# A change to a kernel

A Trainium2 kernel in raw Bass. Each change is traced through the code before it is run; then its result is given, and at the end why.

## The inputs

From the reference program:

~~~python
D_MODEL = 1024
BATCH = 1
SEQ = 256
DEPTH = 2
HEAD_DIM = 64
ROPE_THETA = 10000.0
RMS_EPS = 1e-6
QBLK = 128
NEG_INF = -1e30
GRID_W = 64
NA_HEADS = 8
NA_ROWS = 8
NA_COLS = 16
NA_WIDTH = NA_HEADS * HEAD_DIM
MLA_HEADS = 8
MLA_Q_RANK = 256
MLA_KV_RANK = 128
MLA_NOPE = 64
MLA_ROPE = 32
MLA_V = 64
DIL_PAIRS = ((128, 1), (512, 4), (2048, 16))
DIL_GROUPS = len(DIL_PAIRS)
DIL_HEADS = D_MODEL // HEAD_DIM
D_FF = 4 * D_MODEL
N_EVEN = (DEPTH + 1) // 2
N_ODD = DEPTH // 2
EVEN_IN = 3 * NA_WIDTH + MLA_Q_RANK + MLA_KV_RANK + MLA_ROPE
EVEN_MIX = NA_WIDTH + MLA_HEADS * MLA_V
ODD_IN = DIL_GROUPS * 3 * DIL_HEADS * HEAD_DIM
ODD_MIX = DIL_HEADS * HEAD_DIM
N_A = DEPTH // 2
N_B = DEPTH - N_A
MEM_LEN = 256
MEM_HEADS = 4
MEM_HEAD_DIM = D_MODEL // 8
MEM_WIDTH = MEM_HEADS * MEM_HEAD_DIM
CONV_DIM = D_MODEL
CONV_WIDTH = 3
FOX_HEADS = 8
FOX_HEAD_DIM = D_MODEL // FOX_HEADS
FOX_WIDTH = FOX_HEADS * FOX_HEAD_DIM
D_FF_2 = ((8 * D_MODEL // 3 + 255) // 256) * 256
def setup_inputs(seed=0):
    out = dict(first_inputs(seed))
    for name, value in second_inputs(seed + 1).items():
        if name != "x":
            out[name + "_2"] = value
    return out
def setup_inputs(seed=0):
    import zlib
    import numpy as np
    out = dict(_drawn_inputs(seed))
    spreads = {}
    factors = {'ev_q_norm': 3.533,
     'ffn_norm_2': 3.611,
     'mem_norm_2': 8.0,
     'kv_norm_2': 8.0,
     'final_norm_2': 2.714}
    for name, (base, spread) in spreads.items():
        noise = np.random.default_rng([zlib.crc32(name.encode()), seed]).standard_normal(out[name].shape)
        drawn = base * np.exp(spread * noise) if base else spread * noise
        out[name] = __import__('jax').numpy.asarray(drawn.astype(out[name].dtype))
    for name, factor in factors.items():
        out[name] = (out[name] * factor).astype(out[name].dtype)
    return out
~~~

## The kernel

This version passes the check below. Parts that the changes do not touch are left out, as marked.

~~~python
from contextlib import ExitStack
import numpy as np
import concourse.bass as bass
from concourse import mybir
F32 = mybir.dt.float32
F32R = mybir.dt.float32r
ALU = mybir.AluOpType
ACT = mybir.ActivationFunctionType
AXIS = mybir.AxisListType
P = 128
S = 256
TT = S // P
D = 1024
KD = D // P
CH = 2048
# ... lines 16 to 23 left out
DIL_W = S + 2 * RUN
FF1, FF2 = 4096, 2816
ROWS, GRID = 4, 64
SLOTS = 6
# ... lines 28 to 47 left out
        self.sem, self.n, self.dyn = sem, 0, 0
# ... lines 49 to 66 left out
class Plan:
    def __init__(self):
        self.stages, self.g, self.u, self.down = [], 0, 0, 0
    def add(self, kind, name, chunks=0, uses=0, **more):
        st = dict(kind=kind, name=name, g=self.g, u=self.u, n=chunks, down=self.down, **more)
        self.g += chunks
        self.u += uses
        self.down += kind == "down"
        self.stages.append(st)
        return st
def make_plan(w):
# ... lines 78 to 84 left out
    def up(name, weight, col, chunks, **more):
        p.add("up", name, chunks, chunks, w=weight, col=col, **more)
    def natural(name, weight, col, blocks, ncols=512, **more):
        p.add("natural", name, 2 * blocks, blocks, w=weight, col=col, blocks=blocks,
              ncols=ncols, **more)
    def down(name, weight, rows, ncols=D, ks=2, after="x", src="h", **more):
        p.add("down", name, rows // (ks * P), 0, w=weight, ncols=ncols, ks=ks,
              after=after, src=src, **more)
    norm("mix0")
    natural("latent", w["ev_w_in"], 1536, 1, ncols=416, dest="latent")
    p.add("mla_in", "mla_in")
    up("na_qk", w["ev_w_in"], 0, 1, post="copy", dest="na_qk", latents=True, times=64 ** -0.5)
    up("na_qk", w["ev_w_in"], 256, 1, post="copy", dest="na_qk", at=512, times=64 ** -0.5)
# ... lines 98 to 106 stand in the diff
    norm("mlp0", rows=False, factor="square")
    mem_steps = [("mem_scale", dict(t=0)), ("mem_scale", dict(t=1)), ("mem_rows", {})] + [
        ("mem_turn", dict(blocks=b, gain=GAINS["mem"])) for b in ((0, 1), (2, 3))]
    done = 0
    for chunks, step in zip((2, 2, 2, 2, 2, 6), mem_steps + [None]):
        up("mlp_up", w["mlp_w1"][0], done * TCOLS, chunks, post="relu2", dest="h", at=done * 512)
        done += chunks
# ... lines 114 to 151 left out
def build_program(nc, a, out):
# ... lines 153 to 168 left out
    stages, G_TOTAL = plan.stages, plan.g
    ctx = ExitStack()
    with ctx:
        def sb(name, shape, dt=F32):
            return ctx.enter_context(nc.sbuf_tensor(name, shape, dt))
        def sem(name):
            return ctx.enter_context(nc.semaphore(name))
# ... lines 176 to 181 left out
        X = sb("X", [P, TT, D])
# ... lines 183 to 190 left out
        PS = ctx.enter_context(nc.psum_tensor("PS", [P, 8, 512], F32))
# ... lines 192 to 196 left out
        def region(at, n):
            return U[:, at:at + n]
        H0 = 0
        XS = region(0, 2 * D).rearrange("p (t n) -> p t n", t=TT)
        R = dict(na_qk=2048, na_v=4096, mla_qn=5120, mla_kn=6656, latent=8192, lat_s=9024,
                 c=9792, mla_v=10560, mla_qT=11584, mla_kT=13632, na_bias=15680,
                 sm=18752, pt=20800, kpe=22848)
        MEM = region(16384, 2 * D).rearrange("p (t n) -> p t n", t=TT)
        MEM_S = region(18432, 2 * D).rearrange("p (t n) -> p t n", t=TT)
# ... lines 206 to 234 left out
        chunk_done = sem("chunk_done")
        tile_done = sem("tile_done")
        acc_read = sem("acc_read")
# ... lines 238 to 240 left out
        x_new = sem("x_new")
# ... lines 242 to 253 left out
        rope_tr = sem("rope_tr")
        rope_kept = sem("rope_kept")
        mla_a = sem("mla_a")
# ... lines 257 to 262 stand in the diff
        fox_masked = sem("fox_masked")
        ck_in = sem("ck_in")
        fox_bias = sem("fox_bias")
        s_score = sem("s_score")
        s_soft = sem("s_soft")
# ... lines 268 to 275 left out
        bias_ready = sem("bias_ready")
# ... lines 277 to 318 left out
        for st in stages:
# ... lines 320 to 372 left out
        for st, after in zip(stages, stages[1:]):
# ... lines 374 to 420 left out
        for n, st in enumerate(stages):
# ... lines 422 to 433 left out
            if st["kind"] == "down":
                st["staged0"] = n_staged
                n_staged += st["n"]
                before = stages[n - 1]
                before["next_down"] = st
                st["hosted"] = before["kind"] == "attend"
                st["after_attend"] = before
                st["each"] = before["kind"] == "glu" or before.get("dest") == "h"
# ... lines 442 to 447 stand in the diff
                if st["kind"] == "attend" and st["a0"] <= n < st["a0"] + len(st["what"]):
                    return st["h0"] + n - st["a0"] + 1
        def raw_count(g, slot):
# ... lines 451 to 453 left out
        def down_src(st, j):
            if st["src"] == "c":
# ... lines 456 to 471 left out
        def _(sp):
            for t in range(TT):
                sp.dma_start(X[:, t, :], a["x"][0, t * P:(t + 1) * P, :]).then_inc(x_in[t], 16)
            def load(g, slot, src, ks, n):
# ... lines 476 to 480 left out
                sp.dma_start(dst, src).then_inc(raw_full[slot], 16)
# ... lines 482 to 486 left out
            for st in stages:
                g0, n, kind = st["g"], st["n"], st["kind"]
                w_ = st.get("w")
                slots = (g0 % 2, (g0 + 1) % 2)
# ... lines 491 to 540 left out
            for t in range(TT):
                sp.wait_ge(x_new, x_count - 4 + 2 * (t + 1))
# ... lines 543 to 545 left out
        def _(pe):
            mm, tr = nc.tensor.matmul, nc.tensor.transpose
            def chunk_ready(g, h=1):
                pe.wait_ge(w_lo, 2 * g + h + 1)
            def acc_free(u):
                if not isinstance(u, int) or u >= 2:
                    pe.wait_ge(acc_read, u - 1)
# ... lines 553 to 555 left out
            def up_chunk(g, u, slot, pair, xn=XN, first=True, between=None,
# ... lines 557 to 579 left out
                last.then_inc(chunk_done, 1)
# ... lines 581 to 584 left out
            def natural_chunk(g, slot, pair, c, ncols, between=None, at=0):
# ... lines 586 to 597 left out
                last.then_inc(chunk_done, 1)
            def fill_chunk(st, between=None):
# ... lines 600 to 606 left out
                for t in range(TT):
                    for k in range(KD):
                        if between and (t, k) == (0, 3):
                            between()
                        n = slice(k * TCOLS, (k + 1) * TCOLS)
                        last = three(PS[:, 2 * (u % 2) + t, 0:TCOLS],
                                     XM[:, k, 0, t * P:(t + 1) * P], XM[:, k, 1, t * P:(t + 1) * P],
                                     W_hi[:, g % 2, n], W_lo[:, g % 2, n], k == 0, k == KD - 1)
                last.then_inc(chunk_done, 1)
            def down_chunk(st, g, staged, slot, first, final, tiles=range(TT), last_half=True):
# ... lines 617 to 623 stand in the diff
                    for at, (ks, b) in enumerate(order):
                        if by_half and t == tiles[0] and ks and not any(k for k, _ in order[:at]):
                            chunk_ready(g, 1)
                        x = slice(ks * S + t * P, ks * S + (t + 1) * P)
                        lo, hi = b * 512, min(ncols, b * 512 + 512)
                        n = slice(ks * ncols + lo, ks * ncols + hi)
                        last = three(PS[:, 4 + 2 * t + b, 0:hi - lo],
# ... lines 631 to 633 left out
                        if final and ks == ks_n - 1 and (t, b) != (1, 1):
                            last.then_inc(tile_done, 1)
                if last_half:
                    last.then_inc(chunk_done, 1)
# ... lines 638 to 646 left out
            def turn(st):
                for b in range(4):
                    if st["x0"]:
                        pe.wait_ge(x_new, st["x0"] - (1 if b < 2 else 0))
# ... lines 651 to 662 left out
            def scores(u):
                both = [heads[n] for n in units[u]]
                for e in both:
                    for prev in e["score_prev"]:
                        if heads[prev]["bias"]:
                            pe.wait_ge(s_soft, prev + 1)
# ... lines 669 to 720 left out
                last.then_inc(s_pv, 1)
            def open_attention(st):
                pe.wait_ge(acc_read, st["u"] - 1)
# ... lines 724 to 730 stand in the diff
                pe.wait_ge(f_sum, 1)
                for q in range(TT):
                    last = mm(PS[:, 4, q * 8:q * 8 + 8], f_cum[:, q * P:(q + 1) * P], ident[0:8, 0:8],
# ... lines 734 to 739 left out
            def turn_heads(src, bank, hs):
                for h in hs:
                    for t in range(TT):
                        at = (h % 2) * S + t * P
                        last = tr(PS[0:96, bank + h // 2, at:at + P],
                                  region(src + t * 768 + h * 96, 96), ident)
                last.then_inc(mla_t, 1)
# ... lines 747 to 753 left out
            for st in stages:
                g0, u0, n, kind = st["g"], st["u"], st["n"], st["kind"]
                slots, pairs = (g0 % 2, (g0 + 1) % 2), (u0 % 2, (u0 + 1) % 2)
# ... lines 757 to 775 left out
                elif kind in ("up", "glu"):
                    def body(i, ss=(0, 1)):
                        for s in ss:
                            opens = s == 1 and st.get("next_attend")
                            between, at = opens and (lambda: open_attention(opens)), (0, 4)
                            if st["raised"] and starts(i, s - 1 if n > 1 else 0):
                                between, at = (lambda: spread(st)), (1, 0)
                            if s == 1 and sums_in(st, i):
                                between, at = turn_sums, (1, 0)
                            up_chunk(g0 + 2 * i + s, u0 + 2 * i + s, slots[s], pairs[s],
                                     first=s == 0 and (starts(i) or not st["raised"]),
                                     between=between, at=at, by_k=st["led"] and starts(i, s))
                    if n > 1:
                        after_first(pe, n // 2, body, 2 if st.get("sums") else 1)
                    if n % 2:
                        body(n // 2, (0,))
                elif kind == "conv":
                    for c in range(n):
                        up_chunk(g0 + c, u0 + c, (g0 + c) % 2, (u0 + c) % 2, first=c == 0,
                                 between=(lambda: spread(st)) if c == 1 else None, at=(1, 0))
# ... lines 796 to 807 stand in the diff
                                          between, at=1)
                elif kind == "dilated_in":
                    def turn_rope(i, b, q):
# ... lines 811 to 820 left out
                    def body(i, opens=None):
                        for b in range(6):
                            acc_free(u0 + 6 * i + b)
                            for c in range(2):
                                between, at = None, 0
                                if opens and (b, c) == (5, 1):
                                    between = lambda: open_attention(opens)
                                if starts(i) and (b, c) == (0, 1):
                                    between, at = (lambda: spread(st)), 1
# ... lines 830 to 836 left out
                elif kind == "forget":
# ... lines 838 to 845 left out
                    last.then_inc(chunk_done, 1)
                elif kind == "down":
                    if st["hosted"]:
                        early = {"memory0": 2, "fox": 2}.get(st["after_attend"]["name"], 1)
# ... lines 850 to 857 left out
                    if n == 1:
                        if st["name"] == "uq":
                            pe.wait_ge(x_new, st["x0"])
# ... lines 861 to 870 left out
                elif kind == "mla_turn":
                    pe.wait_ge(mla_p, 1)
                    pe.wait_ge(r_kept, 1)
                    lat = region(R["lat_s"], 768)
                    for b in range(3):
                        for t in range(TT):
                            last = tr(PS[:, 4 + b // 2, (b % 2) * S + t * P:(b % 2) * S + (t + 1) * P],
                                      lat[:, t * 384 + b * P:t * 384 + (b + 1) * P], ident)
# ... lines 879 to 887 stand in the diff
                    def accumulators_read():
                        pe.wait_ge(acc_read, u0)
# ... lines 890 to 898 stand in the diff
                                accumulators_read()
                            if u >= us[-2]:
                                down_half(then, 0, u % 2, u == us[-1])
                            values(u)
                    elif st["name"] == "dilated":
                        for u in us:
                            if u + 1 in us:
                                scores(u + 1)
                            else:
                                pe.wait_ge(s_soft, a0 + m)
# ... lines 909 to 932 left out
                    else:
                        transposes(a0)
                        scores(us[3])
                        for u in us:
# ... lines 937 to 942 left out
                            if u == us[-4]:
                                pe.wait_ge(s_soft, units[us[-2]][0] + 1)
# ... lines 945 to 951 left out
        def _(act):
            A = nc.scalar.activation
            def split_hi(g, slot, hs=(0, 1)):
                if not isinstance(g, int) or g >= 2:
                    act.wait_ge(chunk_done, g - 1)
                act.wait_ge(raw_full[slot], raw_count(g, slot))
                for h in hs:
                    A(W_hi[:, slot, halves(h)], W_raw[:, slot, halves(h)],
                      ACT.Copy).then_inc(w_hi, 1)
            def ahead(g, slot):
                if not isinstance(g, int) or g + 1 < G_TOTAL:
                    split_hi(g + 1, 1 - slot)
            def cross(g, u, pair, times=1.0):
                act.wait_ge(chunk_done, g + 1)
                if not isinstance(u, int) or u >= 2:
                    act.wait_ge(acc_read, u - 1)
                A(T0[:, pair, :].rearrange("p (f t) -> p f t", f=2),
                  PS[:, 2 * pair:2 * pair + 2, S:2 * S], ACT.Copy, scale=times).then_inc(cross_out, 1)
            def square(st, t, again=0):
# ... lines 971 to 974 left out
                src, junk = (MEM, MEM_S) if st["kind"] == "mem_scale" else (X, XS)
                for b in range(2):
                    n = slice(b * 512, b * 512 + 512)
                    if st["kind"] != "mem_scale" and st["x0"]:
                        act.wait_ge(x_new, st["x0"] + 4 * again - 3 + 2 * t + b)
# ... lines 980 to 983 left out
            def keep_rows(st):
                act.wait_ge(r_rows, st["n_rows"])
                A(RR[:], PS[:, 4, 0:S], ACT.Copy, scale=st["norm"]["times"]).then_inc(r_kept, 1)
# ... lines 987 to 994 left out
            def stage_early(st):
                for j in range(min(2, st["n"])):
                    stage_hi(st, j, st["g"] + j, (st["g"] + j) % 2, True)
            def stage_hi(st, j, g, slot, early=False):
# ... lines 999 to 1011 left out
                if not early or st["src"] == "c":
                    act.wait_ge(chunk_done, g - 1)
                A(SX[:, slot, 0, 0:st["ks"] * S], down_src(st, j), ACT.Copy).then_inc(st_hi, 1)
            def exps(n):
                e = heads[n]
                act.wait_ge(s_soft, n + 1)
                for t in range(TT):
                    src = e["probs"] if e["bias"] else e["scores"]
                    A(e["probs"][:, e["cols"][t]], src[:, e["cols"][t]], ACT.Exp,
                      bias=e["mx"][:, t:t + 1], scale=-1.0 if e["bias"] else e["scale"],
                      accum_out=e["z"][:, t:t + 1]).then_inc(s_exp, 1)
            def keep_pt(n, parts=None):
                e = heads[n]
                for g in range(e["parts"]) if parts is None else parts:
# ... lines 1026 to 1028 left out
                    A(e["ptile"][g], e["pt"][g], ACT.Copy).then_inc(s_pte, 1)
# ... lines 1030 to 1034 left out
            for st in stages:
                g0, u0, n, kind = st["g"], st["u"], st["n"], st["kind"]
                slots, pairs = (g0 % 2, (g0 + 1) % 2), (u0 % 2, (u0 + 1) % 2)
# ... lines 1038 to 1072 left out
                elif kind in ("up", "conv", "natural"):
                    def body(i, ss=(0, 1)):
                        for s in ss:
                            if st.get("dest") == "na_v" and s == 1:
                                act.wait_ge(mla_t, 4)
# ... lines 1078 to 1085 stand in the diff
                                if st["next_attend"]["name"] == "memory0":
                                    stage_early(st["next_attend"]["next_down"])
                                exps(st["next_attend"]["a0"])
                                exps(st["next_attend"]["a0"] + 1)
# ... lines 1090 to 1095 stand in the diff
                    elif kind == "conv":
                        for i in range(loops):
                            body(i)
# ... lines 1099 to 1105 stand in the diff
                        body(n // 2, (0,))
                elif kind == "glu":
                    def body(i):
                        for s in range(2):
                            if not (st["led"] and starts(i, s)):
                                ahead(g0 + 2 * i + s, slots[s])
                            if s == 0 and sums_in(st, i):
                                act.wait_ge(f_a, 2)
                                A(f_abs, f_abs, ACT.Ln, bias=1.0).then_inc(f_a, 1)
                            if st.get("sums") and isinstance(i, int) and i + s == 1:
                                A(ST[:, 60 + i:61 + i], G[:, 0:1], ACT.Silu)
                            if s == 1:
# ... lines 1118 to 1121 left out
                                A(T3, T1, ACT.Silu).then_inc(silu_out, 1)
                            cross(g0 + 2 * i + s, u0 + 2 * i + s, pairs[s])
                    if st.get("sums"):
                        act.wait_ge(f_v, 1)
                        A(f_abs, f_abs, ACT.Exp, scale=-1.0).then_inc(f_a, 1)
# ... lines 1127 to 1131 left out
                elif kind == "dilated_in":
                    def keep(i, b):
                        act.wait_ge(rope_tr, 4 * i + b + 1)
                        at = i * DIL_SIZE + (DIL0 + (b // 2) * 2048 + (b % 2) * 1024)
                        A(U[:, bass.ds(at, 1024)],
                          PS[:, 4 + 2 * (b % 2):6 + 2 * (b % 2), :].rearrange("p b n -> p (b n)"),
                          ACT.Copy).then_inc(rope_kept, 1)
# ... lines 1139 to 1148 left out
                elif kind == "down":
                    def body(i):
                        for s in range(2):
                            ahead(g0 + 2 * i + s, slots[s])
                            stage_hi(st, 2 * i + s + 2, g0 + 2 * i + s + 2, slots[s])
                    rounds = 0 if st["hosted"] else max(n - 2, 0) // 2
                    repeat(act, rounds, body)
                    for j in range(2 * rounds, n):
                        if j or not st["hosted"]:
                            ahead(g0 + j, (g0 + j) % 2)
                        if j + 2 < n:
                            stage_hi(st, j + 2, g0 + j + 2, (g0 + j) % 2)
                elif kind == "forget":
                    ahead(g0, slots[0])
                    act.wait_ge(chunk_done, g0 + 1)
                    A(f_cum, PS[0:8, 2 * pairs[0], S:2 * S], ACT.Copy).then_inc(f_a, 1)
                elif kind == "mla_in":
                    act.wait_ge(acc_read, st["u"])
                    lat = region(R["latent"], 832)
                    for t in range(TT):
                        A(T1[:, t * 256:(t + 1) * 256], lat[:, t * 416:t * 416 + 256], ACT.Square,
                          accum_out=ST[:, 4 + t:5 + t])
# ... lines 1171 to 1178 stand in the diff
                    def keep_unit(u):
                        for n_ in units[u]:
                            keep_pt(n_)
                    def exps_unit(u):
# ... lines 1183 to 1194 stand in the diff
                            exps_unit(u + 2)
                            if u == us[-4]:
                                stage_early(then)
                            if u == us[-2]:
                                ahead(then["g"], then["g"] % 2)
                    elif st["name"] == "dilated":
                        exps_unit(us[0])
                        act.wait_ge(chunk_done, g0)
# ... lines 1203 to 1234 left out
        def _(dve):
# ... lines 1236 to 1246 left out
            def ahead(g, slot):
                if not isinstance(g, int) or g + 1 < G_TOTAL:
                    split_lo(g + 1, 1 - slot)
# ... lines 1250 to 1272 left out
            def soft(n):
                e = heads[n]
                dve.wait_ge(s_score, e["unit"] + 1)
                if e["probs_back"] is not None:
                    back = heads[e["probs_back"]]
                    dve.wait_ge(s_pt, back["group"][-1])
                sc = e["scores"].rearrange("p (t n) -> p t n", t=2)
                if e["bias"] is None and e["scale"] == 1.0:
                    V.tensor_reduce(e["mx"], sc, AXIS.X, ALU.max, negate=True).then_inc(s_soft, 1)
                    return
                if e["bias"] is None:
                    link(V.tensor_reduce(e["mx"], sc, AXIS.X, ALU.max, negate=True))
# ... lines 1285 to 1292 stand in the diff
                        add = region(R["na_bias"] + (e["h"] * SLOTS + 2 - 2 * t) * GRID, S)
                    elif e["bias"] == "dil":
                        add = const("dil")[:, t * DIL_W:(t + 1) * DIL_W]
                    else:
                        add = region(fox_bias_at[e["h"]] + t * P, cols.stop - cols.start)
                    last = V.tensor_tensor_reduce(
                        out=e["probs"][:, cols], in0=e["scores"][:, cols], in1=add, scale=-e["masked"],
                        scalar=FAR, op0=ALU.add, op1=ALU.min, accum_out=e["mx"][:, t:t + 1])
                last.then_inc(s_soft, 1)
            def normalise(n):
                e = heads[n]
                dve.wait_ge(s_exp, 2 * n + 2)
                link(V.reciprocal(e["rz"], e["z"]))
                for t in range(TT):
                    pr = e["probs"][:, e["cols"][t]]
                    last = V.tensor_scalar(pr, pr, e["rz"][:, t:t + 1], None, ALU.mult)
                last.then_inc(s_norm, 1)
# ... lines 1310 to 1318 left out
            def open_attention(st):
                soft(st["a0"])
                soft(st["a0"] + 1)
                normalise(st["a0"])
                normalise(st["a0"] + 1)
            def rope32(dst, x, t, h, complete=False):
# ... lines 1325 to 1333 left out
                last.then_inc(mla_p, 1) if complete else link(last)
            def scale_latents():
# ... lines 1336 to 1347 left out
                last.then_inc(mla_p, 1)
# ... lines 1349 to 1360 left out
            def window_bias(hs):
                dve.wait_ge(bias_in[hs[0] // 4], 16)
                rows = len(hs) * SLOTS
                view = region(R["na_bias"] + hs[0] * SLOTS * GRID, rows * GRID).rearrange(
                    "p (r n) -> p r n", r=rows)
                V.tensor_tensor(view, view, const("window").unsqueeze(1).to_broadcast([P, rows, GRID]),
                                ALU.add).then_inc(bias_ready, 1)
            def scale_x(st, rstd):
                for t in range(TT):
                    dve.wait_ge(n_rstd, 2 * st["i"] + t + 1)
                    for b in range(2):
                        h = slice(b * 512, b * 512 + 512)
                        V.scalar_tensor_tensor(X[:, t, h], X[:, t, h], rstd(t), GF[:, h],
                                               ALU.mult, ALU.mult).then_inc(x_new, 1)
            dve.wait_ge(first_in, 32)
            for st in stages:
                g0, u0, n, kind = st["g"], st["u"], st["n"], st["kind"]
                slots, pairs = (g0 % 2, (g0 + 1) % 2), (u0 % 2, (u0 + 1) % 2)
# ... lines 1379 to 1390 left out
                elif kind in ("norm", "fill"):
# ... lines 1392 to 1408 left out
                    if st.get("fill"):
                        f = st["fill"]
                        at = RB[f"mem_{f['what']}{f['l']}"]
                        if f["what"] == "k":
                            add_halves(st, region(at + f["c"] * 512, 512), u0, pairs[0]
                                       ).then_inc(acc_read, 1)
                        else:
                            dve.wait_ge(chunk_done, g0 + 1)
                            dst = region(at, 1024).rearrange("p (t n) -> p t n", t=2)
                            V.tensor_copy(dst[:, :, f["c"] * TCOLS:(f["c"] + 1) * TCOLS],
                                          PS[:, 2 * pairs[0]:2 * pairs[0] + 2, 0:TCOLS]
                                          ).then_inc(acc_read, 1)
# ... lines 1421 to 1423 left out
                elif kind == "up":
# ... lines 1425 to 1427 left out
                    def body(i, ss=(0, 1)):
                        for s in ss:
# ... lines 1430 to 1436 left out
                            dve.wait_ge(chunk_done, g + 1)
                            dst = U[:, bass.ds(at + c * 512, 512)]
                            if st["post"] == "copy":
                                add_halves(st, dst, u0 + c, pairs[s]).then_inc(up_sum, 1)
                                if starts(i, s):
                                    dve.wait_ge(r_kept, rows_at)
                                by_rows(dst, st["sum0"] + c + 1).then_inc(acc_read, 1)
                            else:
# ... lines 1445 to 1447 left out
                                add_halves(st, T1, u0 + c, pairs[s]).then_inc(acc_read, 1)
                                dve.wait_ge(acc_read, u0 + c + 1)
# ... lines 1450 to 1455 left out
                elif kind == "glu":
                    def body(i):
                        if not (st["led"] and starts(i)):
                            ahead(g0 + 2 * i, slots[0])
                        dve.wait_ge(chunk_done, g0 + 2 * i + 1)
                        dve.wait_ge(h_done, st["h0"] + i)
                        add_halves(st, T1, u0 + 2 * i, pairs[0]).then_inc(acc_read, 1)
# ... lines 1463 to 1469 left out
                        dve.wait_ge(acc_read, u0 + 2 * i + 1)
# ... lines 1471 to 1478 left out
                        dve.wait_ge(chunk_done, g0 + 2 * i + 2)
                        add_halves(st, T2, u0 + 2 * i + 1, pairs[1]).then_inc(acc_read, 1)
                        if sums_in(st, i):
                            dve.wait_ge(f_turn, 1)
                            V.tensor_copy(ST[:, 32:48], PS[:, 4, 0:16]).then_inc(f_col, 1)
                        dve.wait_ge(acc_read, u0 + 2 * i + 2)
                        dve.wait_ge(silu_out, st["silu0"] + i + 1)
                        V.tensor_tensor(U[:, bass.ds(H0 + i * 512, 512)], T3, T2,
                                        ALU.mult).then_inc(h_done, 1)
                    after_first(dve, n // 2, body, 6 if st.get("sums") else 1)
                elif kind == "natural":
# ... lines 1490 to 1499 stand in the diff
                        at = dest_at[st["dest"]] + b * 1024
                        for t in range(1 if st.get("next_attend") else TT):
# ... lines 1502 to 1507 stand in the diff
                    def wide(table, t, lo, hi):
                        return table[:, t * 64 + lo:t * 64 + hi].unsqueeze(1).to_broadcast([P, 8, hi - lo])
                    def scale_tables():
# ... lines 1511 to 1524 left out
                    def body(i, opens=None):
                        for b in range(6):
# ... lines 1527 to 1533 left out
                            dve.wait_ge(chunk_done, g0 + 12 * i + 2 * b + 2)
                            p = (u0 + b) % 2
                            if b >= 4 and i:
# ... lines 1537 to 1544 left out
                                last.then_inc(acc_read, 1)
                                continue
                            if b >= 4:
# ... lines 1548 to 1552 left out
                                last.then_inc(acc_read, 1)
# ... lines 1554 to 1565 left out
                            last.then_inc(acc_read, 1)
# ... lines 1567 to 1569 left out
                elif kind == "conv":
                    for c in range(4):
                        for part in range(3):
# ... lines 1573 to 1580 left out
                            add_halves(st, dst, u0 + j, (u0 + j) % 2).then_inc(up_sum, 1)
# ... lines 1582 to 1584 left out
                            by_rows(dst, st["sum0"] + j + 1).then_inc(acc_read, 1)
                elif kind == "down":
# ... lines 1587 to 1598 left out
                    done = 3 * st["down"]
                    for t in range(TT):
                        y = PS[:, 4 + 2 * t:6 + 2 * t, :].rearrange("p b n -> p (b n)")
                        if st["after"] == "x":
                            for b in range(2):
                                if (t, b) != (1, 1):
                                    dve.wait_ge(tile_done, done + 2 * t + b + 1)
                                else:
                                    dve.wait_ge(chunk_done, g0 + n)
                                h = slice(b * 512, b * 512 + 512)
                                if t == 0 and g0 + n < G_TOTAL:
                                    split_lo(g0 + n, (g0 + n) % 2, (b,))
                                if st.get("factor"):
                                    dve.wait_ge(n_factor, st["n_factors"])
                                V.scalar_tensor_tensor(X[:, t, h], y[:, h],
# ... lines 1614 to 1627 stand in the diff
                            V.tensor_copy(region(R["mla_v"] + t * 512, 512)
# ... lines 1629 to 1636 stand in the diff
                        for t in range(TT):
                            kn = region(R["mla_kn"] + t * 768, 768).rearrange("p (h d) -> p h d", h=8)
                            last = V.tensor_copy(kn[:, :, 64:96], KPE[:, t * 32:(t + 1) * 32]
                                                 .unsqueeze(1).to_broadcast([P, 8, 32]))
                        last.then_inc(mla_p, 1)
                elif kind == "mla_turn":
                    dve.wait_ge(mla_t, 1)
                    for b in range(3):
                        col = GAINS["q_norm"] + b if b < 2 else GAINS["ckv_norm"]
                        V.tensor_scalar(region(R["c"] + b * S, S),
# ... lines 1647 to 1659 stand in the diff
                    dve.wait_ge(f_a, 1)
                    V.tensor_tensor(f_z, PS[0:8, 2 * pairs[0], 0:S], f_cum, ALU.add).then_inc(acc_read, 1)
                    dve.wait_ge(acc_read, u0 + 1)
                    link(V.tensor_tensor(f_z, f_z, RR[0:8, :], ALU.mult))
                    link(V.tensor_scalar(f_z, f_z, G[0:8, GAINS["b_f"]:GAINS["b_f"] + 1], None, ALU.add))
                    V.tensor_scalar(f_min, f_z, 0.0, None, ALU.min)
                    V.scalar_tensor_tensor(f_abs, f_z, -1.0, f_z, ALU.mult, ALU.max).then_inc(f_v, 1)
                elif kind == "attend":
                    a0, m = st["a0"], len(st["what"])
                    us, then = st["units"], st["next_down"]
                    def normalise_unit(u):
                        for n_ in units[u]:
                            normalise(n_)
                    def soft_unit(u):
                        for n_ in units[u] if u in us else ():
                            soft(n_)
# ... lines 1676 to 1684 stand in the diff
                            soft_unit(u + 2)
                        second_chunk()
                        output(us[-1])
                    elif st["name"] == "dilated":
# ... lines 1689 to 1719 left out
        def _(pool):
# ... lines 1721 to 1728 left out
            def power(cols, done, out=None):
                pool.wait_ge(pool_chain, chain.value())
                return nc.gpsimd.tensor_tensor(cols if out is None else out, cols,
                                               ST[:, 62:62 + cols.shape[1]], ALU.pow).then_inc(done, 1)
# ... lines 1733 to 1736 left out
            for st in stages:
# ... lines 1738 to 1747 left out
                elif kind == "norm":
# ... lines 1749 to 1751 left out
                    done = 2 * st["i"] + 2
# ... lines 1753 to 1762 left out
                    if st["factor"]:
                        pool.wait_ge(n_rstd, done)
# ... lines 1765 to 1770 left out
                if kind == "mla_in":
                    pool.wait_ge(mla_a, 1)
                    rstd(ST[:, 4:6], 256, mla_r)
                    rstd(ST[:, 6:8], 128, mla_r)
                if kind == "down":
# ... lines 1776 to 1789 left out
                    if st["name"] == "ev_o":
                        pool.wait_ge(x_new, st["x0"] + 4)
                        pool.dma_start(MEM, a["mem_2"][0].rearrange("(t p) n -> p t n", p=P)
                                       ).then_inc(mem_in, 16)
                    if st["name"] in ("od_o", "b_out"):
                        pool.wait_ge(x_new, st["x0"] + 4)
# ... lines 1796 to 1810 left out
                elif kind == "conv":
# ... lines 1812 to 1818 left out
                    for c in range(4):
# ... lines 1820 to 1825 left out
                        pool.wait_ge(acc_read, st["u"] + 3 * c + 3)
# ... lines 1827 to 1889 left out
def kernel(**inputs):
# ... lines 1891 to 1904 left out
    na = [np.take(rpb[:, first:first + SLOTS], rel, axis=2).transpose(2, 0, 1, 3)
# ... lines 1906 to 1917 left out
~~~

## The check

Each version is built for the chip and then run in the instruction-level simulator with its race detector on. The run must end, and the outputs must be finite and agree with the reference within bounds. A version can fail by a data race, a semaphore race, a deadlock, NaN or inf, wrong values, a read of memory that it has not written, or a refusal by the build. The simulator fills memory that was never written with NaN and refuses most reads of bytes that still belong to an earlier tile.

## Change 1, to the kernel above

~~~diff
--- before.py
+++ after.py
@@ -98,9 +98,10 @@
     p.add("mla_turn", "mla_turn")
     up("na_qk", w["ev_w_in"], 512, 1, post="copy", dest="na_qk", at=1024)
     down("ukv", w["ev_w_ukv"], 128, ks=1, after="kv", src="c")
-    up("na_qk", w["ev_w_in"], 768, 1, post="copy", dest="na_qk", at=1536)
-    p.add("mla_k", "mla_k", 0, 2)
+    up("na_qk", w["ev_w_in"], 768, 1, post="copy", dest="na_qk", at=1536, stages="uq")
+    p.add("mla_k", "mla_k", hs=range(0, 4), nth=0)
     down("uq", w["ev_w_uq"], 256, ncols=768, after="q", src="c")
+    p.add("mla_k", "mla_k", hs=range(4, 8), nth=1)
     natural("na_v", w["ev_w_in"], 1024, 1, dest="na_v")
     p.add("attend", "even", what=[("na", h) for h in range(8)] + [("mla", h) for h in range(8)])
     down("ev_o", w["ev_w_o"], 1024)
@@ -257,6 +258,7 @@
         mla_r = sem("mla_r")
         mla_p = sem("mla_p")
         mla_t = sem("mla_t")
+        mla_kept = sem("mla_kept")
         xm_done = sem("xm_done")
         f_v, f_a = sem("f_v"), sem("f_a")
         f_sum, f_turn, f_col = sem("f_sum"), sem("f_turn"), sem("f_col")
@@ -442,6 +444,7 @@
             if st["kind"] == "attend":
                 stages[n - 1]["next_attend"] = st
                 st["v_kept"] = 1 if st["name"] == "even" else 3
+        uq = next(x for x in stages if x["name"] == "uq")
         before_heads = lambda st: len(stages[stages.index(st) - 1]["what"])
         def e_out_done(n):
             for st in stages:
@@ -617,7 +620,7 @@
                 pe.wait_ge(st_lo, staged)
                 ncols, ks_n = st["ncols"], st["ks"]
                 by_half = (ncols, ks_n) == (D, 2)
-                chunk_ready(g, 0 if by_half else 1)
+                chunk_ready(g, 0 if by_half or ks_n * ncols <= CH // 2 else 1)
                 for t in tiles:
                     steps = [(ks, b) for ks in range(ks_n) for b in range(2)]
                     order = sorted(steps, key=lambda x: x[1]) if final else steps
@@ -724,7 +727,7 @@
                 if st["name"] == "dilated":
                     pe.wait_ge(rope_kept, 4 * DIL_G)
                 if st["name"] == "even":
-                    pe.wait_ge(mla_a, 2)
+                    pe.wait_ge(x_new, uq["x0"] + 4)
                 for u in st["units"][:opened(st)]:
                     scores(u)
             def turn_sums():
@@ -796,12 +799,17 @@
                 elif kind == "natural":
                     for b in range(st["blocks"]):
                         acc_free(u0 + b)
+                        if st["dest"] == "na_v":
+                            pe.wait_ge(mla_kept, 1)
+                        def turn_queries():
+                            pe.wait_ge(mla_p, 3)
+                            pe.wait_ge(s_soft, 4)
+                            turn_heads(R["mla_qn"], 4, range(8))
                         for c in range(2):
+                            opens = c == 0 and st.get("next_attend")
+                            between = opens and (lambda: open_attention(opens))
                             if st["dest"] == "na_v" and c == 1:
-                                pe.wait_ge(mla_p, 3)
-                                turn_heads(R["mla_qn"], 4, range(8))
-                            opens = c == 1 and st.get("next_attend")
-                            between = opens and (lambda: open_attention(opens))
+                                between = turn_queries
                             if st["raised"] and (b, c) == (0, 1):
                                 between = lambda: spread(st)
                             natural_chunk(g0 + 2 * b + c, slots[c], (u0 + b) % 2, c, st["ncols"],
@@ -879,9 +887,8 @@
                     last.then_inc(mla_t, 1)
                 elif kind == "mla_k":
                     pe.wait_ge(mla_p, 2)
-                    for b in range(2):
-                        acc_free(u0 + b)
-                        turn_heads(R["mla_kn"], 2 * pairs[b] - 2 * b, range(4 * b, 4 * b + 4))
+                    pe.wait_ge(acc_read, u0 - 1 + st["nth"])
+                    turn_heads(R["mla_kn"], 2 * pairs[st["nth"]] - 2 * st["nth"], st["hs"])
                 elif kind == "attend":
                     a0, m = st["a0"], len(st["what"])
                     us, then = st["units"], st["next_down"]
@@ -890,9 +897,12 @@
                         if st["paired"]:
                             pe.wait_ge(v_kept, st["v_kept"])
                     if st["name"] == "even":
+                        pe.wait_ge(mla_kept, 2)
                         for u in us:
                             for n_ in units[u]:
                                 transposes(n_)
+                            if u == us[0]:
+                                pe.wait_ge(mla_a, 2)
                             if u + 2 in us:
                                 scores(u + 2)
                             if u == us[0]:
@@ -1078,8 +1088,17 @@
                                 A(region(R["mla_qT"], 2048)[0:96, :],
                                   PS[0:96, 4:8, :].rearrange("p b n -> p (b n)"),
                                   ACT.Copy).then_inc(mla_a, 1)
-                            if not (st["led"] and starts(i, s)):
+                            if st.get("stages"):
+                                stage_early(uq)
+                            if early_c:
+                                split_hi(g0 + 1, slots[1], (0,))
+                                stage_early(early_c)
+                                split_hi(g0 + 1, slots[1], (1,))
+                            elif not (st["led"] and starts(i, s)):
                                 ahead(g0 + 2 * i + s, slots[s])
+                            if st.get("dest") == "na_v" and s == 0:
+                                for n_ in range(4):
+                                    exps(n_)
                             if st["raised"] and starts(i, s - 1 if n > 1 else 0):
                                 keep_rows(st)
                             if kind == "up" and s == 1 and st.get("next_attend"):
@@ -1090,6 +1109,7 @@
                             if kind != "natural":
                                 cross(g0 + 2 * i + s, u0 + 2 * i + s, pairs[s], st.get("times", 1.0))
                     early = st.get("next_down")
+                    early_c = early if early and early["src"] == "c" else None
                     loops = n // 2 - bool(early and n > 1)
                     if loops and (st["led"] or st["raised"]) and kind != "conv":
                         after_first(act, loops, body)
@@ -1099,7 +1119,8 @@
                     else:
                         repeat(act, loops, body)
                     if early:
-                        stage_early(early)
+                        if not early_c:
+                            stage_early(early)
                         if n > 1:
                             body(n // 2 - 1)
                     if n % 2:
@@ -1171,8 +1192,21 @@
                         last = A(T2[:, t * 256:t * 256 + P], lat[:, t * 416 + 256:t * 416 + 384],
                                  ACT.Square, accum_out=ST[:, 6 + t:7 + t])
                     last.then_inc(mla_a, 1)
+                    if st["name"] == "uq":
+                        for t in range(TT):
+                            if t == 0:
+                                act.wait_ge(tile_done, 3 * st["down"] + 2)
+                            else:
+                                act.wait_ge(chunk_done, g0 + n)
+                            A(region(R["mla_qn"] + t * 768, 768),
+                              PS[:, 4 + 2 * t:6 + 2 * t, :].rearrange("p b n -> p (b n)")[:, 0:768],
+                              ACT.Copy).then_inc(x_new, 2)
                 elif kind == "mla_k":
-                    stage_early(st["next_down"])
+                    b = st["nth"]
+                    act.wait_ge(mla_t, 2 + b)
+                    A(region(R["mla_kT"] + b * 1024, 1024)[0:96, :],
+                      PS[0:96, 2 * pairs[b]:2 * pairs[b] + 2, :].rearrange("p b n -> p (b n)"),
+                      ACT.Copy).then_inc(mla_kept, 1)
                 elif kind == "attend":
                     a0, m = st["a0"], len(st["what"])
                     us, then = st["units"], st["next_down"]
@@ -1183,12 +1217,10 @@
                         for n_ in units[u] if u in us else ():
                             exps(n_)
                     if st["name"] == "even":
-                        exps_unit(us[0])
                         act.wait_ge(chunk_done, g0)
                         A(region(R["na_v"] + 512, 512), PS[:, st["taken"] + 1, :], ACT.Copy,
                           scale=rstd_of(1)).then_inc(v_kept, 1)
                         keep_unit(us[0])
-                        exps_unit(us[1])
                         exps_unit(us[2])
                         for u in us[1:]:
                             keep_unit(u)
@@ -1285,8 +1317,8 @@
                     V.tensor_scalar(e["mx"], e["mx"], e["scale"], None,
                                     ALU.mult).then_inc(s_soft, 1)
                     return
-                if (e["bias"], e["h"]) == ("na", 0):
-                    dve.wait_ge(bias_ready, 2)
+                if (e["bias"], e["h"]) in (("na", 0), ("na", 4)):
+                    dve.wait_ge(bias_ready, 1 + e["h"] // 4)
                 for t in range(TT):
                     cols = e["cols"][t]
                     if e["bias"] == "na":
@@ -1490,10 +1522,15 @@
                     ncols = st["ncols"]
                     for b in range(st["blocks"]):
                         for c in range(2):
+                            if st.get("next_attend") and c == 1:
+                                for n_ in range(4):
+                                    soft(n_)
+                                for n_ in range(4):
+                                    normalise(n_)
+                                window_bias(range(4, 8))
+                                continue
                             if not (st["led"] and starts(b, c)):
                                 ahead(g0 + 2 * b + c, slots[c])
-                        if st.get("next_attend"):
-                            open_attention(st["next_attend"])
                         dve.wait_ge(n_rstd, 2 * st["norm"]["i"] + 2)
                         dve.wait_ge(chunk_done, g0 + 2 * b + 2)
                         p = (u0 + b) % 2
@@ -1502,6 +1539,8 @@
                             last = V.tensor_scalar(region(at + t * ncols, ncols), PS[:, 2 * p + t, 0:ncols],
                                                    rstd_of(t), None, ALU.mult)
                         last.then_inc(acc_read, 1)
+                        if st.get("next_attend"):
+                            ahead(g0 + 2 * b + 1, slots[1])
                 elif kind == "dilated_in":
                     dve.wait_ge(consts_in, 16)
                     cosd, sind = const("cosd"), const("sind")
@@ -1614,14 +1653,11 @@
                                                        factor_of(t) if st.get("factor") else 1.0,
                                                        X[:, t, h], ALU.mult, ALU.add).then_inc(x_new, 1)
                             continue
-                        if t == 0:
-                            dve.wait_ge(tile_done, done + 2)
-                        else:
-                            dve.wait_ge(chunk_done, g0 + n)
-                        if st["after"] == "q":
-                            V.tensor_copy(region(R["mla_qn"] + t * 768, 768),
-                                          y[:, 0:768]).then_inc(x_new, 2)
-                        else:
+                        if st["after"] == "kv":
+                            if t == 0:
+                                dve.wait_ge(tile_done, done + 2)
+                            else:
+                                dve.wait_ge(chunk_done, g0 + n)
                             yh = y.rearrange("p (h d) -> p h d", h=8)
                             kn = region(R["mla_kn"] + t * 768, 768).rearrange("p (h d) -> p h d", h=8)
                             V.tensor_copy(kn[:, :, 0:64], yh[:, :, 0:64])
@@ -1629,8 +1665,8 @@
                                           .rearrange("p (h d) -> p h d", h=8),
                                           yh[:, :, 64:128]).then_inc(x_new, 2)
                     if st["after"] == "q":
-                        dve.wait_ge(x_new, st["x0"] + 4)
                         for t in range(TT):
+                            dve.wait_ge(x_new, st["x0"] + 2 * t + 2)
                             q = region(R["mla_qn"] + t * 768, 768).rearrange("p (h d) -> p h d", h=8)
                             rope32(q[:, :, 64:96], q[:, :, 64:96], t, 8, t == TT - 1)
                     if st["after"] == "kv":
@@ -1647,13 +1683,8 @@
                                         PS[:, 4 + b // 2, (b % 2) * S:(b % 2 + 1) * S],
                                         G[:, col:col + 1], None, ALU.mult).then_inc(h_done, 1)
                 elif kind == "mla_k":
-                    window_bias(range(0, 4))
-                    for b in range(2):
-                        dve.wait_ge(mla_t, 2 + b)
-                        V.tensor_copy(region(R["mla_kT"] + b * 1024, 1024)[0:96, :],
-                                      PS[0:96, 2 * pairs[b]:2 * pairs[b] + 2, :]
-                                      .rearrange("p b n -> p (b n)")).then_inc(acc_read, 1)
-                    window_bias(range(4, 8))
+                    if st["nth"] == 1:
+                        window_bias(range(0, 4))
                 elif kind == "forget":
                     ahead(g0, slots[0])
                     dve.wait_ge(chunk_done, g0 + 1)
@@ -1676,9 +1707,8 @@
                     def second_chunk():
                         ahead(then["g"], then["g"] % 2)
                     if st["name"] == "even":
-                        soft_unit(us[1])
                         for u in us:
-                            if u + 1 in us:
+                            if u > us[0] and u + 1 in us:
                                 normalise_unit(u + 1)
                             if u > us[0]:
                                 output(u - 1)
~~~

### Trace

1. The diff in order.
   - Plan: the `up` at column 768 gains `stages="uq"`. `mla_k` (2 uses) becomes two 0-use stages around `down("uq")`, with `hs` and `nth`.
   - New semaphore `mla_kept`; new name `uq`, the stage of that name.
   - `down_chunk`: the first half of the chunk suffices if `ks_n * ncols <= 1024`.
   - PE `open_attention` ("even") waits on `x_new` for `uq["x0"] + 4`, instead of `mla_a` 2.
   - PE `natural`: a `mla_kept` 1 wait; scores open inside chunk 0; query turns move inside chunk 1.
   - PE `mla_k`: one half per stage, on `acc_read`.
   - PE `attend`: waits for `mla_kept` 2 and `mla_a` 2.
   - ACT up/natural: early staging of `uq`, `early_c`, `exps` of heads 0 to 3.
   - ACT: new copies of banks 4 to 7 into `mla_qn` with `x_new` +2, printed after `last.then_inc(mla_a, 1)`; `mla_k` copies `mla_kT`.
   - ACT `attend`: two `exps_unit` calls leave.
   - DVE: `bias_ready` wait split; `natural` does soft and normalise; `down` loses the `mla_qn` copy; RoPE waits per tile; `mla_k` keeps only a `window_bias`; `attend` loses first-unit work.

2. Plan numbers. Let the 768 `up` be chunk g and accumulator use u. Then `uq` is chunk g+1 (256/(2*128) = 1 chunk), and `na_v` is chunks g+2 and g+3. Both `mla_k` stages see `u0` = u+1, since `uq` has 0 uses. With `u0` for that value, `na_v` uses pair `u0 % 2`.

3. `mla_k` on PE. Does it overwrite an unread accumulator? For nth 0 the banks are `2*pairs[0] + h//2`, h 0 to 3, that is both banks of pair `u0 % 2`, last used by `u0-2`; `acc_read >= u0-1` covers it. For nth 1 the bank base is `2*pairs[1] - 2` and h 4 to 7 add 2 and 3, so both banks of the other pair; its last use is `u0-1`, covered by `acc_read >= u0`. Closed.

4. Who frees those banks? ACT copies each half after `mla_t` 2 and 3, raising `mla_kept` to 1 and 2. `na_v` writes pair `u0 % 2` after `pe.wait_ge(mla_kept, 1)`, and the attention transposes come after `pe.wait_ge(mla_kept, 2)`. The exact banks of early scores stand in omitted lines; `turn_queries` into 4 to 7 waits for `s_soft` 4, which fits heads 0 to 3 lying there. Nothing printed contradicts that.

5. `down_chunk`: `ukv` has ks 1 and ncols 1024, so 1024 <= 1024 and half 0 (1024 of 2048 columns) is enough. `uq` has 2*768 = 1536, so it still takes half 1. Correct counts.

6. `early_c`: for the 512 `up`, n = 1, `loops` = 0, `next_down` = `ukv` with src "c". `body(0, (0,))` runs after the assignment of `early_c`, so the closure sees it. Half 0 split, staging, half 1 split: `w_hi` still rises by 2. Closed. For the 768 `up`, `stage_early(uq)` waits `chunk_done >= g`, that is `ukv` finished; `SX` slot (g+1)%2 was last `ukv`'s at g-1. Free.

7. The moved query copy. Before, DVE in `down` ran `V.tensor_copy(region(R["mla_qn"] ...), y[:, 0:768]).then_inc(x_new, 2)` twice, so `x_new` went from `x0` to `x0 + 4`. That code is removed, and the `tile_done` and `chunk_done` waits remain only for "kv". DVE now does `dve.wait_ge(x_new, st["x0"] + 2 * t + 2)` for `after == "q"`. Which ACT stage raises `x_new`?

8. The new ACT block sits directly after `last.then_inc(mla_a, 1)`, at the same indent, and before `elif kind == "mla_k":`. The preceding lines, `act.wait_ge(acc_read, st["u"])`, `lat = region(R["latent"], 832)` and the squares into `T1` and `T2`, belong to `elif kind == "mla_in":`. ACT's `elif kind == "down":` branch stands earlier and ends with `stage_hi(st, j + 2, ...)`; `forget` and `mla_in` follow it. So `if st["name"] == "uq":` is evaluated only when `kind == "mla_in"`.

9. Can it ever be true? The only `mla_in` stage is `p.add("mla_in", "mla_in")`, whose name is "mla_in". `down("uq", ...)` has kind "down" and takes the earlier branch. The two copies are never emitted, for t = 0 or t = 1. `mla_qn` gets no projected queries and `x_new` no +4 for `uq`.

10. Could another producer fill the count? The passing code has `x0` as the count before the two +2 increments, since its RoPE waited for `x0 + 4` right after them. The other printed `x_new` increments are DVE's own: the `ukv` copies (earlier, already in `x0`), the "x" downs and `scale_x`. Those after `uq` stand behind the blocked wait on DVE's own queue. VectorE is strict FIFO by the Trainium skill's page on TensorE, so they cannot pass it.

11. Follow the stall. DVE reaches `uq`, waits for `x0 + 2` with the value at `x0`, and stops. PE finishes chunk g+1, turns the second half of `mla_kn`, then in `na_v` chunk 0 `open_attention` waits `x_new >= uq["x0"] + 4`, or earlier at a `w_lo` that DVE would supply. ACT passes both `mla_k` copies and stops in `na_v` at `exps(0)` on `s_soft`, which DVE never raises. No engine can move.

12. Remaining places. `window_bias(range(0, 4))` precedes `soft(0)`, which waits `bias_ready` 1, and head 4 waits 2 after the second call: consistent. `exps` of heads 0 to 3 on ACT follow `s_soft` 1 to 4; `normalise` follows `s_exp` 2n+2; chunk 1's low half is split by DVE before `soft`. These show no second cycle. `chunk_ready`, `mla_p` and `mla_t` counts (4 turns) agree.

13. Weighing. No certain earlier race or refusal is seen: the new waits for banks and slots fit. The misplaced block leaves `x_new` four short on every schedule, and DVE waits on it before attention begins. The forecast is a hang at the `uq` stage.

Verdict before the run: it deadlocks (chance of passing: 3 in 100).

### Result

The version deadlocked.

~~~text
DeadlockException: Deadlock detected!
simulate(): machine quiescent with 57 timeline(s) still parked — deadlock:
  core 0 I-10266: parked on SemWait { wait: SyncWait { sync_type: semaphore, id: 119, ant_name: Some("x_new"), wait_mode: sem_ge_imm, wait_value: Some(6), wait_reg: None }, receive_overhead_ns: 7 }
  core 0 I-1148: parked on SemWait { wait: SyncWait { sync_type: semaphore, id: 119, ant_name: Some("x_new"), wait_mode: sem_ge_imm, wait_value: Some(8), wait_reg: None }, receive_overhead_ns: 29 }
[cut]
~~~

## Trying a fix

Steps 8 and 9 found this. With `uq["x0"]` = 4, the parked `x_new` waits fit DVE's first RoPE wait (6) and PE's `open_attention` (8). The cut message names neither engine. The copies belong in ACT's `down` branch, behind `ahead`.

~~~diff
--- before.py
+++ after.py
@@ -1180,4 +1180,13 @@
                         if j + 2 < n:
                             stage_hi(st, j + 2, g0 + j + 2, (g0 + j) % 2)
+                    if st["name"] == "uq":
+                        for t in range(TT):
+                            if t == 0:
+                                act.wait_ge(tile_done, 3 * st["down"] + 2)
+                            else:
+                                act.wait_ge(chunk_done, g0 + n)
+                            A(region(R["mla_qn"] + t * 768, 768),
+                              PS[:, 4 + 2 * t:6 + 2 * t, :].rearrange("p b n -> p (b n)")[:, 0:768],
+                              ACT.Copy).then_inc(x_new, 2)
                 elif kind == "forget":
                     ahead(g0, slots[0])
@@ -1193,13 +1202,4 @@
                                  ACT.Square, accum_out=ST[:, 6 + t:7 + t])
                     last.then_inc(mla_a, 1)
-                    if st["name"] == "uq":
-                        for t in range(TT):
-                            if t == 0:
-                                act.wait_ge(tile_done, 3 * st["down"] + 2)
-                            else:
-                                act.wait_ge(chunk_done, g0 + n)
-                            A(region(R["mla_qn"] + t * 768, 768),
-                              PS[:, 4 + 2 * t:6 + 2 * t, :].rearrange("p b n -> p (b n)")[:, 0:768],
-                              ACT.Copy).then_inc(x_new, 2)
                 elif kind == "mla_k":
                     b = st["nth"]
~~~

ACT now raises `x_new` from 4 to 6 and 8, after `tile_done` and `chunk_done` show each query tile finished. DVE's RoPE and PE's early scores then proceed, and banks 4 to 7 are refilled only after both copies. PE already reached its wait for 8, so staging and the first turns work. The risk left is a hidden race in the early attention: score banks, probability regions or omitted waits that no run has yet reached. Chance of passing: 84 in 100.

The patched version passed the check.

The run confirms that the moved copies bring `x_new` to both awaited counts, and that the early attention behind them passes the check; it was not run on a chip. The patch cures the fault and adds no wait beyond the two that stand in the moved block, which are now emitted with it. It gives up no part of the change: ACT still makes the query copies, queued behind its `ahead` for the next chunk. No other printed block shows the same misplacement.

## Why change 1 failed

The rule comes from the code: a wait needs an increment that the build emits, so the block must stand in the branch that the stage's kind selects. Before the change, DVE's own `down` branch held both the copies with their increments and the RoPE wait behind them. A chip would hang too (not run); the Trainium skill's page on debugging hangs lists unsatisfiable semaphore waits as a cause.

The trace in hindsight. The forecast was right, and steps 8 and 9 decided it. One clause of step 1 is false: it says that DVE's `attend` loses first-unit work, but what leaves, `soft_unit(us[1])` and the `normalise_unit(u + 1)` at `us[0]`, is work on the second unit. The forecast does not rest on it. Of step 11's two places for PE, the message likely settles on `open_attention`, not "earlier at a `w_lo`". Step 4 rested on left-out lines for the banks of the early scores; the deadlock comes before that is tested, and only the passing run of the patched version bears on it. Steps 7 and 10 recount correctly.

To carry over. When a change moves or adds a semaphore's producer, check that its block stands in a branch which the named stage actually takes, so that its increments are emitted, and that they can be reached without first passing a wait that counts on them.
